# A change to a kernel

A Trainium2 kernel in raw Bass. Each change is traced through the code before it is run; then its result is given, and at the end why.

## The inputs

From the reference program:

~~~python
D_MODEL = 1024
BATCH = 1
SEQ = 256
DEPTH = 2
N_MIXERS = 3
HEAD_DIM = 64
N_HEADS = D_MODEL // HEAD_DIM
D_FF = 2816
RMS_EPS = 1e-6
ROPE_THETA = 10000.0
BLOCK_Q = 128
NEG = -1e30
NSA_GROUPS = 4
NSA_REP = N_HEADS // NSA_GROUPS
NSA_CMP_LEN = 32
NSA_CMP_STRIDE = 16
NSA_CMP_HIDDEN = 2 * HEAD_DIM
NSA_SLC_LEN = 64
NSA_TOPK = 16
NSA_WINDOW = 512
NSA_SLC_QBLOCK = 32
NSA_FORCE_BONUS = 1e4
SWA_KV_HEADS = 2
SWA_REP = N_HEADS // SWA_KV_HEADS
SWA_WINDOW = 128
FOX_HEADS = N_HEADS
N_A = len(range(0, DEPTH, N_MIXERS))
N_B = len(range(1, DEPTH, N_MIXERS))
N_C = len(range(2, DEPTH, N_MIXERS))
Q_WIDTH = N_HEADS * HEAD_DIM
NSA_KV_WIDTH = 3 * 2 * NSA_GROUPS * HEAD_DIM
NSA_IN = Q_WIDTH + NSA_KV_WIDTH + 3 * N_HEADS
SWA_IN = Q_WIDTH + 2 * SWA_KV_HEADS * HEAD_DIM
FOX_IN = 3 * FOX_HEADS * HEAD_DIM + FOX_HEADS
DEPTH_2 = 1
ATTN_HEADS = 8
ATTN_WIDTH = D_MODEL // 2
ATTN_HEAD_DIM = ATTN_WIDTH // ATTN_HEADS
MLSTM_HEADS = 4
MLSTM_WIDTH = D_MODEL - ATTN_WIDTH
def setup_inputs(seed=0):
    out = dict(first_inputs(seed))
    for name, value in second_inputs(seed + 1).items():
        if name != "x":
            out[name + "_2"] = value
    for name, value in third_inputs(seed + 2).items():
        if name != "x":
            out[name + "_3"] = value
    return out
def setup_inputs(seed=0):
    import zlib
    import numpy as np
    out = dict(_drawn_inputs(seed))
    spreads = {}
    factors = {'nsa_ck_pe': 2.844,
     'norm_gains_3': 4.643,
     'gla_w_gate_up_3': 3.509,
     'gla_b_gate_3': 8.0,
     'gla_head_norm_3': 8.0}
    for name, (base, spread) in spreads.items():
        noise = np.random.default_rng([zlib.crc32(name.encode()), seed]).standard_normal(out[name].shape)
        drawn = base * np.exp(spread * noise) if base else spread * noise
        out[name] = jnp.asarray(drawn.astype(out[name].dtype))
    for name, factor in factors.items():
        out[name] = (out[name] * factor).astype(out[name].dtype)
    return out
~~~

## The kernel

This version passes the check below. Parts that the changes do not touch are left out, as marked.

~~~python
from contextlib import ExitStack
import numpy as np
import concourse.bass as bass
from concourse import mybir
from concourse.alu_op_type import AluOpType as ALU
F32 = mybir.dt.float32
F32R = mybir.dt.float32r
U32 = mybir.dt.uint32
ACT = mybir.ActivationFunctionType
AX = mybir.AxisListType
P = 128
TOKENS = 256
TT = TOKENS // P
D = 1024
KC = D // P
HEAD = 64
HEADS = D // HEAD
# ... lines 18 to 21 left out
BLK = 512
# ... lines 23 to 37 left out
def constant_table():
    i = np.arange(P)
    row, col = i[:, None], i[None, :]
# ... lines 41 to 55 left out
    tok = np.arange(TOKENS).reshape(TT, P).T[:, :, None]
# ... lines 57 to 91 left out
def part_of(n):
    return slice(n * BLK, (n + 1) * BLK)
class Signal:
    def __init__(self, sem):
        self.sem, self.planned = sem, 0
    def plan(self, n):
        base = self.planned
        self.planned += n
        return base
def wait_all(eng, pairs):
    for sem, value in pairs:
        if value > 0:
            eng.wait_ge(sem, value)
class Core:
# ... lines 106 to 109 left out
        def sig(name):
            return Signal(ctx.enter_context(nc.semaphore(name)))
        def split(name, *shape):
            return ctx.enter_context(nc.sbuf_tensor(name, [P, *shape], F32R))
        self.sb, self.sig = sb, sig
# ... lines 115 to 118 left out
        self.feat_hi = split("feat_hi", KC, TOKENS)
        self.feat_lo = split("feat_lo", KC, TOKENS)
        self.in_hi = split("in_hi", RING, UNIT)
        self.in_lo = split("in_lo", RING, UNIT)
# ... lines 123 to 128 left out
        at = nc.sbuf_base
        self.proj = sb("proj", TT, PROJ_COLS)
# ... lines 131 to 137 left out
        at = nc.sbuf_base
        self.arena = sb("arena", ARENA)
# ... lines 140 to 146 left out
        at = nc.sbuf_base - 4 * 2 * KC * TOKENS
        self.before_r = placed("before_r", at, F32R, 2, P)
        self.ident_r = placed("ident_r", at + 4 * 2 * P, F32R, P)
        self.feat2_hi = placed("feat2_hi", at, F32R, KC, TOKENS)
        self.feat2_lo = placed("feat2_lo", at + 4 * KC * TOKENS, F32R, KC, TOKENS)
        self.duo = [ctx.enter_context(nc.psum_tensor(f"duo{i}", [P, 2, 512], F32)) for i in range(4)]
        self.bank = [self.duo[i // 2][:, i % 2, :] for i in range(8)]
# ... lines 154 to 164 left out
        self.turn_hi = sig("turn_hi")
        self.turn_lo = sig("turn_lo")
# ... lines 167 to 175 left out
        self.acc_read_act = sig("acc_read_act")
        self.acc_read_dve = sig("acc_read_dve")
# ... lines 178 to 194 left out
        self.turned = sig("turned")
# ... lines 196 to 202 left out
    def c(self, name, lo=0, hi=None):
        at, n = CONST_COLS[name]
        return self.const[:, at + lo:at + (n if hi is None else hi)]
    def stat(self, name, lo=0, n=TT):
        at = STAT_AT[name] + lo
# ... lines 208 to 210 left out
    def col(self, name, chunk, n=1):
        at, _ = COL_AT[name]
        return self.cols[:, at + chunk:at + chunk + n]
    def dve_link(self, dve, ins):
        self.dve_n += 1
        ins.then_inc(self.dve_step.sem, 1)
        dve.wait_ge(self.dve_step.sem, self.dve_n)
# ... lines 218 to 224 left out
        pool.wait_ge(self.pool_step.sem, self.pool_n)
class Stage:
    def __init__(self, core, before):
        self.k, self.before = core, before.done if before else []
        self.feeds = before
        self.done = self.before
# ... lines 231 to 236 stand in the diff
        pass
    def vector(self, dve):
        pass
    def gpsimd(self, pool):
        pass
    def sync(self, sp):
        pass
def split_hi(k, act, landed, used, hi_ready, raw, hi, g, m, n):
    s = g % RING
    act.wait_ge(landed[s].sem, m * (16 // RING) + 16 * (g // RING + 1))
    if not isinstance(m, int) or g + m >= RING:
        act.wait_ge(used.sem, m + g - RING + 1)
    act.copy(hi[:, s, 0:n], raw[:, s, 0:n]).then_inc(hi_ready.sem, 1)
def split_lo(k, dve, hi_ready, lo_ready, raw, hi, lo, g, m, n):
    s = g % RING
    dve.wait_ge(hi_ready.sem, m + g + 1)
    dve.tensor_tensor(lo[:, s, 0:n], raw[:, s, 0:n], hi[:, s, 0:n].bitcast(F32), ALU.subtract).then_inc(lo_ready.sem, 1)
def in_hi(k, act, g, m=0):
    split_hi(k, act, k.in_landed, k.in_used, k.in_hi_ready, k.ring_in, k.in_hi, g, m, UNIT)
def in_lo(k, dve, g, m=0):
    split_lo(k, dve, k.in_hi_ready, k.in_lo_ready, k.ring_in, k.in_hi, k.in_lo, g, m, UNIT)
def in_lo_half(k, dve, g, half):
# ... lines 259 to 262 left out
    ins = dve.tensor_tensor(k.in_lo[:, s, part], k.ring_in[:, s, part], k.in_hi[:, s, part].bitcast(F32), ALU.subtract)
# ... lines 264 to 266 left out
    def __init__(self, core, before):
        super().__init__(core, before)
        self.u0 = core.in_units
        self.done = []
    def scalar(self, act):
        for i in range(RING):
            in_hi(self.k, act, self.u0 + i)
    def vector(self, dve):
        for i in range(RING):
            in_lo(self.k, dve, self.u0 + i)
class Load(Stage):
    EARLY = P + TOKENS
    early_hi, early_lo = 0, 0
    def __init__(self, core, before=None):
        super().__init__(core, before)
        core.ident_landed.plan(32)
        core.consts_landed.plan(16)
        for half in core.x_landed:
            half.plan(16)
        self.done = [(core.ident_landed.sem, 32)]
# ... lines 287 to 304 left out
    def sync(self, sp):
# ... lines 306 to 309 left out
        for n in range(2):
            sp.dma_start(k.x[:, :, part_of(n)], k.dram["x"].rearrange("(t p) d -> p t d", p=P)[:, :, part_of(n)]).then_inc(k.x_landed[n].sem, 16)
class ConstWait(Stage):
    def __init__(self, core, before):
        super().__init__(core, before)
# ... lines 315 to 318 left out
    def scalar(self, act):
        self._wait(act)
    def vector(self, dve):
        self._wait(dve)
    def gpsimd(self, pool):
        self._wait(pool)
class Store(Stage):
    def __init__(self, core, before):
        super().__init__(core, before)
        self.stored = core.sig("stored")
    def sync(self, sp):
        k = self.k
        out = k.dram["out"].rearrange("(t p) d -> p t d", p=P)
        for i, (t, n) in enumerate(REGIONS):
            self.feeds.wait_x(sp, i + 1)
            sp.dma_start(out[:, t, part_of(n)], k.x[:, t, part_of(n)]).then_inc(self.stored.sem, 16)
        sp.wait_ge(self.stored.sem, 16 * len(REGIONS))
class Turn(Stage):
    def __init__(self, core, before, src, dst, chunks, scale=None, shift=None):
        super().__init__(core, before)
        self.src, self.dst, self.chunks, self.scale, self.shift = src, dst, chunks, scale, shift
        assert chunks % 2 == 0
        self.banks = chunks // 2
        self.t0 = core.turned.plan(self.banks)
        self.a0 = core.turn_read_act.plan((self.banks + 1) // 2)
        self.d0 = core.turn_read_dve.plan(self.banks // 2)
        self.done = [(core.turn_read_act.sem, self.a0 + (self.banks + 1) // 2),
                     (core.turn_read_dve.sem, self.d0 + self.banks // 2)]
    def tensor(self, pe):
        k = self.k
        wait_all(pe, self.before)
        for b in range(self.banks):
            if b >= 4:
                if b % 2 == 0:
                    pe.wait_ge(k.turn_read_act.sem, self.a0 + b // 2 - 1)
                else:
                    pe.wait_ge(k.turn_read_dve.sem, self.d0 + b // 2 - 1)
# ... lines 356 to 359 left out
            last.then_inc(k.turned.sem, 1)
    def _read(self, eng, is_act, b):
# ... lines 362 to 365 left out
        for j in range(2):
            c = 2 * b + j
            out, src = self.dst[:, c, :], k.bank[b % 4][:, j * TOKENS:(j + 1) * TOKENS]
# ... lines 369 to 378 left out
    def scalar(self, act):
        wait_all(act, self.before)
        for b in range(0, self.banks, 2):
            act.wait_ge(self.k.turned.sem, self.t0 + b + 1)
            self._read(act, True, b).then_inc(self.k.turn_read_act.sem, 1)
    def vector(self, dve):
        wait_all(dve, self.before)
        for b in range(1, self.banks, 2):
            dve.wait_ge(self.k.turned.sem, self.t0 + b + 1)
            self._read(dve, False, b).then_inc(self.k.turn_read_dve.sem, 1)
def feat_wait(pe, stage, c):
    each = stage.feeds.feat_each
    if each and c % each == 0:
        pe.wait_ge(stage.k.turn_lo.sem, stage.feeds.l0 + c // each + 1)
class Feed(Stage):
    def __init__(self, core, before, gain, after_ffn, for_silu=False, for_relu=False):
        super().__init__(core, before)
# ... lines 396 to 401 stand in the diff
        self.s0, self.q0 = core.squares_ready.plan(1), core.squares_dve_ready.plan(1)
        self.r0 = core.rstd_ready.plan(1)
        self.hr0 = core.half_rstd_ready.plan(int(for_silu))
        self.e0 = core.eps_scaled.plan(int(for_relu))
        self.done = [(core.turn_lo.sem, self.l0 + KC)]
    def home(self, c):
        k = self.k
        if self.after_ffn:
            return k.bank[4 + c][:, 0:TOKENS] if c < 4 else k.bank[c - 4][:, 0:TOKENS]
        return k.bank[c % 4][:, (c // 4) * TOKENS:(c // 4 + 1) * TOKENS]
    def turn(self, pe, half):
        k = self.k
        self.feeds.wait_x(pe, 2 * (half + 1))
        for c in range(4 * half, 4 * half + 4):
            if half and not self.after_ffn:
                pe.wait_ge(k.turn_lo.sem, self.l0 + c - 3)
            for t in range(TT):
                last = pe.transpose(self.home(c)[:, t * P:(t + 1) * P], k.x[:, t, c * P:(c + 1) * P], k.c("ident"))
            last.then_inc(k.turned.sem, 1)
    def hi(self, act, c):
        k = self.k
        act.wait_ge(k.turned.sem, self.t0 + c + 1)
        act.activation(self.feat_hi[:, c, :], self.home(c), ACT.Copy, scale=k.col(self.gain, c)).then_inc(k.turn_hi.sem, 1)
    def lo(self, dve, c):
        k = self.k
        dve.wait_ge(k.turn_hi.sem, self.h0 + c + 1)
        dve.scalar_tensor_tensor(self.feat_lo[:, c, :], self.home(c), k.col(self.gain, c), self.feat_hi[:, c, :].bitcast(F32),
                                 ALU.mult, ALU.subtract).then_inc(k.turn_lo.sem, 1)
    def scalar(self, act):
        k = self.k
        for c in range(self.feeds.early_hi, 4):
            self.hi(act, c)
        self.feeds.late_hi(act)
        for c in range(4, KC):
            self.hi(act, c)
        self.feeds.wait_x(act, 3)
        act.activation(k.y[:, 0, :], k.x[:, 0, :], ACT.Square, accum_out=k.stat("squares", 0, 1)).then_inc(k.squares_ready.sem, 1)
    def vector(self, dve):
        k = self.k
        for c in range(self.feeds.early_lo, KC):
            self.lo(dve, c)
        self.feeds.late_lo(dve)
        self.feeds.wait_x(dve, 4)
        dve.tensor_tensor_reduce(k.y[:, 1, :], k.x[:, 1, :], k.x[:, 1, :], 1.0, 0.0,
                                 ALU.mult, ALU.add, k.stat("squares", 1, 1)).then_inc(k.squares_dve_ready.sem, 1)
    def gpsimd(self, pool):
# ... lines 448 to 451 left out
        pool.tensor_tensor(k.stat("rstd"), k.stat("mean"), k.minus_half[:, 0:TT], ALU.pow).then_inc(k.rstd_ready.sem, 1)
        if self.for_silu:
            pool.wait_ge(k.rstd_ready.sem, self.r0 + 1)
            pool.tensor_scalar(k.stat("half_rstd"), k.stat("rstd"), 0.5, 0.0, ALU.mult, ALU.add).then_inc(k.half_rstd_ready.sem, 1)
# ... lines 456 to 458 left out
    def wait_rstd(self, eng):
        eng.wait_ge(self.k.rstd_ready.sem, self.r0 + 1)
    def rstd(self, t):
        return self.k.stat("rstd", t, 1)
class FeatTurn(Stage):
    def __init__(self, core, before, src, scale=None, shift=None):
        super().__init__(core, before)
        self.src, self.scale, self.shift = src, scale, shift
        self.banks = KC // 2
        self.feat_each = 2
        self.t0, self.h0, self.l0 = core.turned.plan(self.banks), core.turn_hi.plan(self.banks), core.turn_lo.plan(self.banks)
        self.done = [(core.turn_lo.sem, self.l0 + self.banks)]
    def tensor(self, pe):
        k = self.k
        wait_all(pe, self.before)
        for b in range(self.banks):
# ... lines 475 to 477 left out
            last.then_inc(k.turned.sem, 1)
    def scalar(self, act):
        k = self.k
        wait_all(act, self.before)
        for b in range(self.banks):
# ... lines 483 to 485 left out
            else:
                for c in (2 * b, 2 * b + 1):
                    out, src = k.feat_hi[:, c, :], k.bank[b][:, (c % 2) * TOKENS:(c % 2 + 1) * TOKENS]
# ... lines 489 to 493 left out
    def vector(self, dve):
        k = self.k
        wait_all(dve, self.before)
        for b in range(self.banks):
# ... lines 498 to 501 left out
            else:
                for c in (2 * b, 2 * b + 1):
                    out, src = k.feat_lo[:, c, :], k.bank[b][:, (c % 2) * TOKENS:(c % 2 + 1) * TOKENS]
# ... lines 505 to 512 left out
def feat_from(k, dve, value, lo_chunk, hi_chunk):
    hi, lo = k.feat_hi[:, lo_chunk:hi_chunk, :], k.feat_lo[:, lo_chunk:hi_chunk, :]
    k.dve_link(dve, dve.tensor_copy(hi, value))
    return dve.tensor_tensor(lo, value, hi.bitcast(F32), ALU.subtract)
class Rstd(Stage):
    def __init__(self, core, before, src, groups, width, out=None, row=None, row_home=None):
        super().__init__(core, before)
        self.row_home = row_home
        self.src, self.groups, self.width, self.out = src, groups, width, out
# ... lines 522 to 527 left out
        self.done = [(core.normed_dve.sem, self.n0 + groups)]
# ... lines 529 to 560 left out
    def vector(self, dve):
# ... lines 562 to 569 left out
        for g in range(self.groups):
            rstd = k.small[:, 16 + g:17 + g]
# ... lines 572 to 588 left out
        self.m0, self.f0 = core.mean_ready.plan(1), core.factor_ready.plan(1)
        self.l0 = core.row_landed.plan(16)
        self.x0 = core.x_ready.plan(4)
        self.done = [(core.x_ready.sem, self.x0 + 4)]
# ... lines 593 to 650 left out
class FeedForward(Stage):
    early_hi, early_lo = 0, 2
    def __init__(self, core, before, w_in, w_down, silu, how, free, last=False, gate=None):
        super().__init__(core, before)
        self.last, self.free, self.gate = last, free, gate
        self.w_in, self.w_down, self.silu, self.how = core.dram[w_in], core.dram[w_down], silu, how
# ... lines 657 to 660 left out
        self.feat_hi, self.feat_lo = (before.feat_hi, before.feat_lo) if isinstance(before, Feed) else (core.feat_hi, core.feat_lo)
        self.late_scale = silu and isinstance(before, Feed)
        self.u0, self.w0 = core.in_units, core.down_units
# ... lines 664 to 677 left out
    def acc(self, t, n):
        return self.k.bank[t * 2 + n][:]
# ... lines 680 to 718 left out
        hi, lo = k.in_hi[:, s, w], k.in_lo[:, s, w]
# ... lines 720 to 816 left out
    def _units(self, eng, split_in, split_down, use, after_two=None):
# ... lines 818 to 832 left out
    def scalar(self, act):
        k = self.k
        wait_all(act, self.free)
        self._units(act, in_hi, self._down_hi, self._activate, self.gate.scalar if self.gate else None)
        if self.how != "norm":
            in_hi(k, act, self.late)
    def _multiply(self, dve, m, j):
        k, n = self.k, TOKENS if self.silu else 2 * TOKENS
        up, whole, hi = k.bank[4 + j][:, 512 - n:512], k.act[:, j, 0:n], k.hid_hi[:, j, 0:n]
        if self.late_scale:
# ... lines 843 to 845 left out
            dve.wait_ge(k.in_used.sem, m + (self.u0 + j + 1))
# ... lines 847 to 854 left out
        dve.tensor_tensor(k.hid_lo[:, j, 0:n], whole, hi.bitcast(F32), ALU.subtract).then_inc(k.hid_ready.sem, 1)
    def _diagonals(self, dve):
        k = self.k
        self.feeds.wait_rstd(dve)
        for t in range(TT):
            dve.tensor_scalar(self.diagonal[:, t, :], k.c("ident"), self.feeds.rstd(t), None, ALU.mult).then_inc(k.diagonal_ready.sem, 1)
    def _residual(self, dve, i):
        k, (t, n) = self.k, REGIONS[i]
        x, acc = k.x[:, t, part_of(n)], self.acc(t, n)
# ... lines 864 to 869 left out
    def vector(self, dve):
# ... lines 871 to 875 left out
        if self.how == "half_rstd":
            dve.wait_ge(k.half_rstd_ready.sem, self.feeds.hr0 + 1)
        else:
            self.gate.wait_row(dve)
# ... lines 880 to 884 left out
                    self.follow.lo(dve, c)
            self._residual(dve, i)
        if not self.follow:
            in_lo(k, dve, self.late)
def gated_add(k, dve, acc, t, n):
    part = part_of(n)
    k.dve_link(dve, dve.tensor_tensor(k.y[:, t, part], acc, k.row[:, part], ALU.mult))
# ... lines 892 to 917 stand in the diff
    def wait_acc(self, eng, t, b):
        if t == 0:
            eng.wait_ge(self.k.acc_ready.sem, self.ar0 + b + 1)
        else:
            eng.wait_ge(self.k.in_used.sem, self.u0 + 2 * b + 2)
    def wait_region(self, eng, i):
        t, n = REGIONS[i]
# ... lines 925 to 927 left out
    def late_hi(self, act):
        in_hi(self.k, act, self.late)
    def late_lo(self, dve):
        in_lo(self.k, dve, self.late)
    def sync(self, sp):
        k = self.k
        for b, (lo, hi) in enumerate(self.blocks):
            for h in range(2):
                g = self.u0 + 2 * b + h
                s = g % RING
                if g >= RING:
                    sp.wait_ge(k.in_lo_ready.sem, g - RING + 1)
                sp.dma_start(k.ring_in[:, s, :].rearrange("p (c n) -> p c n", c=4)[:, :, 0:hi - lo],
                             self.w[h * BLK:(h + 1) * BLK, lo:hi].rearrange("(c p) n -> p c n", p=P)).then_inc(k.in_landed[s].sem, 16)
    def tensor(self, pe):
        k = self.k
        if not self.feeds.feat_each:
# ... lines 945 to 952 stand in the diff
                pe.wait_ge(k.in_lo_ready.sem, g + 1)
                w_hi = k.in_hi[:, s, :].rearrange("p (c n) -> p c n", c=4)[:, :, 0:hi - lo]
                w_lo = k.in_lo[:, s, :].rearrange("p (c n) -> p c n", c=4)[:, :, 0:hi - lo]
                for t in range(TT):
                    out = self.acc(t, b)
                    for c in range(4):
# ... lines 959 to 976 stand in the diff
                self.gate.tensor(pe)
    def scalar(self, act):
        k = self.k
        scale = self.feeds if isinstance(self.feeds, Feed) else None
        if not isinstance(self.feeds, Feed):
            wait_all(act, self.before)
        for b, (lo, hi) in enumerate(self.blocks):
            if b == 1 and self.how == "add" and self.follow:
                for c in range(self.early_hi):
                    self.follow.hi(act, c)
            in_hi(k, act, self.u0 + 2 * b + 2)
            if self.how == "store":
# ... lines 989 to 991 left out
                out = self.dst[:, 0, lo:hi]
# ... lines 993 to 996 left out
                last.then_inc(k.acc_read_act.sem, 1)
# ... lines 998 to 1012 left out
    def vector(self, dve):
        k = self.k
        scale = self.feeds if isinstance(self.feeds, Feed) else None
# ... lines 1016 to 1019 left out
        for b, (lo, hi) in enumerate(self.blocks):
# ... lines 1021 to 1024 left out
            if self.how == "store":
# ... lines 1026 to 1033 left out
                last.then_inc(k.acc_read_dve.sem, 1)
# ... lines 1035 to 1054 left out
        self.done = [(core.rope_done.sem, self.r0 + self.dsts)]
# ... lines 1056 to 1064 left out
        for t, at, q, _, heads in self._views():
# ... lines 1066 to 1073 left out
        for t, at, q, _, heads in self._views():
# ... lines 1075 to 1078 left out
        for t, at, q, dsts, heads in self._views():
# ... lines 1080 to 1083 left out
    def __init__(self, q, k, v, gate=None):
        self.q, self.k, self.v, self.gate = q, k, v, gate
class Attention(Stage):
    def __init__(self, core, before, groups, mask, at, out, sinks=None, opener=None):
# ... lines 1088 to 1104 left out
        self.done = [(k.att_out.sem, self.out0 + len(groups))]
# ... lines 1106 to 1109 left out
        bank = k.bank[j % 2]
# ... lines 1111 to 1125 left out
        bank = k.bank[4 + g % 2]
# ... lines 1127 to 1131 left out
        pT, lo = self.pT[j % 2], slot * HEAD
# ... lines 1133 to 1151 left out
        for t, lo, hi in ((0, 0, P), (1, P, 3 * P)):
# ... lines 1153 to 1155 left out
        scale = HEAD ** -0.5
# ... lines 1157 to 1188 left out
        scale = HEAD ** -0.5
# ... lines 1190 to 1208 left out
class StickBreaking(Stage):
# ... lines 1210 to 1221 left out
        self.feat_each = 1
        self.z0, self.ab0, self.lg0 = k.sb_scored.plan(n), k.sb_abs.plan(n), k.sb_logs.plan(n)
        self.sp0, self.sum0, self.w0 = k.sb_softplus.plan(n), k.sb_sums.plan(n), k.sb_weights.plan(n)
        self.pv0, self.h0, self.l0 = k.sb_valued.plan(n), k.turn_hi.plan(n), k.turn_lo.plan(n)
        self.c0 = k.sb_consts.plan(2)
        self.done = [(k.turn_lo.sem, self.l0 + n)]
# ... lines 1228 to 1231 left out
        bank = [k.bank[2 * (i % 3) + odd] for odd in range(2)]
# ... lines 1233 to 1252 left out
        bank, w = k.bank[6 + i % 2], self.w[i % 2]
# ... lines 1254 to 1259 left out
    def tensor(self, pe):
# ... lines 1261 to 1263 left out
        for step in range(n + 2):
# ... lines 1265 to 1271 left out
            if step >= 2:
                pe.wait_ge(k.sb_weights.sem, self.w0 + step - 1)
                if step >= 4:
                    pe.wait_ge(k.turn_lo.sem, self.l0 + step - 3)
                self._values(pe, step - 2)
    def scalar(self, act):
        k, n = self.k, self.n
        wait_all(act, self.before)
        act.copy(k.ident_r[:], k.c("ident")).then_inc(k.sb_consts.sem, 1)
        act.copy(k.before_r[:], k.c("beforeadd").unsqueeze(1).broadcast_to([P, 2, P])).then_inc(k.sb_consts.sem, 1)
        act.preload_act_table_set("natural_log_exp_and_others")
        for step in range(n + 3):
# ... lines 1284 to 1289 left out
            if step >= 3:
                i = step - 3
                act.wait_ge(k.sb_valued.sem, self.pv0 + i + 1)
                act.copy(k.feat_hi[:, i, :], k.bank[6 + i % 2][:, 0:TOKENS]).then_inc(k.turn_hi.sem, 1)
# ... lines 1294 to 1298 left out
    def vector(self, dve):
        k, n = self.k, self.n
        wait_all(dve, self.before)
        for step in range(n + 3):
# ... lines 1303 to 1308 left out
            if step < n:
                dve.wait_ge(k.sb_scored.sem, self.z0 + step + 1)
                if step >= 2:
                    dve.wait_ge(k.sb_softplus.sem, self.sp0 + step - 1)
                dve.tensor_scalar(self.e[step % 2].bitcast(U32), self._pair(step).bitcast(U32), 0x7FFFFFFF, None, ALU.bitwise_and).then_inc(k.sb_abs.sem, 1)
            if step >= 3:
                i = step - 3
# ... lines 1316 to 1341 stand in the diff
        self.out, self.a, self.b, self.silu = out, a, b, silu
        self.s0 = core.silu_ready.plan(TT if silu else 0)
        self.d0 = core.product_done.plan(TT)
        self.done = [(core.product_done.sem, self.d0 + TT)]
    def scalar(self, act):
        if self.silu:
            wait_all(act, self.before)
            for t in range(TT):
                act.activation(self.a(t), self.a(t), ACT.Silu).then_inc(self.k.silu_ready.sem, 1)
    def vector(self, dve):
        wait_all(dve, self.before)
        for t in range(TT):
            if self.silu:
                dve.wait_ge(self.k.silu_ready.sem, self.s0 + t + 1)
            dve.tensor_tensor(self.out(t), self.a(t), self.b(t), ALU.mult).then_inc(self.k.product_done.sem, 1)
def heads_view(k, at, chunks):
    return k.arena[:, at:at + chunks * TOKENS].rearrange("p (c n) -> p c n", c=chunks)
def o_to_x(core, before, w_out, how):
    turn = FeatTurn(core, before, lambda t, c: core.y[:, t, c * P:(c + 1) * P])
    return [turn, Linear(core, turn, w_out, how)]
def stick_breaking(core, before, w_qkv, w_o):
    k = core
    proj = Linear(k, before, w_qkv, "store", dst=k.proj)
    qk = heads_view(k, 0, 16)
    turn = Turn(k, proj, lambda t, c: k.proj[:, t, c * P:(c + 1) * P], qk, 16,
                scale=lambda c: HEAD ** -0.5 if c < KC else 1.0)
    rows = lambda h: slice((h % 2) * HEAD, (h % 2 + 1) * HEAD)
    att = StickBreaking(k, turn, lambda h: qk[rows(h), h // 2, :], lambda h: qk[rows(h), KC + h // 2, :],
                        lambda h, t: k.proj[:, t, 2 * D + h * HEAD:2 * D + (h + 1) * HEAD], 16 * TOKENS)
# ... lines 1371 to 1382 stand in the diff
    sinks = Sinks(k, proj, 18000)
    kd = k.arena[:, 10000:10000 + 512].rearrange("p (t g two d) -> p t g two d", t=TT, g=2, two=2)
    view = lambda lo, n: (lambda t: k.proj[:, t, lo:lo + n * HEAD].rearrange("p (n d) -> p n d", d=HEAD))
    rope = Rope(k, sinks, [(view(0, 16), [view(0, 16)], 16),
                           (view(D, 2), [lambda t: kd[:, t, :, 0, :], lambda t: kd[:, t, :, 1, :]], 2)], 11000)
    qk = heads_view(k, 0, 10)
    turn = Turn(k, rope, lambda t, c: k.proj[:, t, c * P:(c + 1) * P] if c < KC
                else kd[:, t, c - KC, :, :].rearrange("p two d -> p (two d)"), qk, 10)
    rows = lambda h: slice((h % 2) * HEAD, (h % 2 + 1) * HEAD)
    def job(h):
        g = h // 8
        return Job(lambda t: qk[rows(h), h // 2, t * P:(t + 1) * P], lambda lo, hi: qk[rows(h), KC + g, lo:hi],
                   lambda t: k.proj[:, t, D + 128 + g * HEAD:D + 128 + (g + 1) * HEAD])
    att = Attention(k, turn, [[(s, job(4 * g + s)) for s in range(4)] for g in range(4)], "window", 2560, k.y,
                    sinks=lambda j, neg: sinks.minus(j) if neg else sinks.plain(j))
    return [proj, sinks, rope, turn, att] + o_to_x(k, att, "swa_w_out", "add")
class Sinks(Stage):
    def __init__(self, core, before, at):
        super().__init__(core, before)
        self.s = core.arena[:, at:at + 32]
        self.l0 = core.row_landed.plan(16)
        self.n0 = core.sinks_ready.plan(1)
        self.done = self.before + [(core.sinks_ready.sem, self.n0 + 1)]
# ... lines 1406 to 1409 left out
    def gpsimd(self, pool):
# ... lines 1411 to 1413 left out
        pool.wait_ge(k.row_landed.sem, self.l0 + 16)
        pool.tensor_scalar(self.s[:, 16:32], self.s[:, 0:16], -1.0, None, ALU.mult).then_inc(k.sinks_ready.sem, 1)
def more_signals(k):
# ... lines 1417 to 1445 left out
    k.cmp_keys = k.sig("cmp_keys")
    k.cmp_keys_read = k.sig("cmp_keys_read")
    k.cmp_scored = k.sig("cmp_scored")
    k.cmp_probs_in = k.sig("cmp_probs_in")
    k.cmp_probs = k.sig("cmp_probs")
    k.cmp_turned = k.sig("cmp_turned")
# ... lines 1452 to 1458 stand in the diff
class Gates(Stage):
    def __init__(self, core, before, at):
        super().__init__(core, before)
        self.g = core.arena[:, at:at + TT * 48].rearrange("p (t n) -> p t n", t=TT)
        self.e0 = core.gate_exp.plan(1)
        self.d0 = core.gates_ready.plan(1)
        self.done = self.before + [(core.gates_ready.sem, self.d0 + 1)]
    def scalar(self, act):
        wait_all(act, self.before)
        act.activation(self.g[:], self.k.proj[:, :, 2560:2608], ACT.Exp, scale=-1.0).then_inc(self.k.gate_exp.sem, 1)
    def vector(self, dve):
        k = self.k
        dve.wait_ge(k.gate_exp.sem, self.e0 + 1)
        k.dve_link(dve, dve.tensor_scalar(self.g[:], self.g[:], 1.0, None, ALU.add))
        dve.reciprocal(self.g[:], self.g[:]).then_inc(k.gates_ready.sem, 1)
class Compress(Stage):
    def __init__(self, core, before, q, kT, vT, gates, at):
# ... lines 1476 to 1494 left out
        self.turned = self.w1[0].rearrange("p l h -> p (l h)")[:, 0:8 * P].rearrange("p (t g n) -> p t g n", t=TT, g=4)
# ... lines 1496 to 1508 left out
        self.done = [(k.cmp_turned_read.sem, self.tr0 + 2)]
# ... lines 1510 to 1552 left out
    def scalar(self, act):
        k = self.k
        wait_all(act, self.before)
        act.wait_ge(k.cmp_gelu.sem, self.gelu0 + 1)
        act.activation(self.hid[2], self.hid[1], ACT.Exp, scale=-2.0 * float(np.sqrt(2.0 / np.pi))).then_inc(k.cmp_act.sem, 1)
        act.wait_ge(k.cmp_probs_in.sem, self.pi0 + 1)
        act.activation(self.s, self.s, ACT.Exp).then_inc(k.cmp_act.sem, 1)
    def vector(self, dve):
        k, n = self.k, CMP_N
        wait_all(dve, self.before)
        for i, src in enumerate((self.kT, self.vT)):
# ... lines 1564 to 1590 left out
        half = HEADS // 2 * n
        for t in range(TT):
            for odd in range(2):
                mask = k.c("cmpadd", t * n, (t + 1) * n).unsqueeze(1).broadcast_to([P, HEADS // 2, n])
                src = k.bank[4 + odd][:, t * half:(t + 1) * half].rearrange("p (h n) -> p h n", n=n)
                ins = dve.scalar_tensor_tensor(s3[:, t * HEADS + odd:(t + 1) * HEADS:2, :], src, HEAD ** -0.5, mask, ALU.mult, ALU.add)
# ... lines 1597 to 1604 left out
        for t in range(TT):
            ok = k.c("cmp01", t * n, (t + 1) * n).unsqueeze(1).broadcast_to([P, HEADS, n])
            v = s3[:, t * HEADS:(t + 1) * HEADS, :]
            ins = dve.tensor_tensor(v, v, ok, ALU.mult)
# ... lines 1609 to 1621 left out
def nsa(core, before, spread):
    k = core
    proj = Linear(k, before, "nsa_w_in", "store", dst=k.proj, spread=spread)
# ... lines 1625 to 1633 left out
    T = heads_view(k, 0, 24)
    turn = Turn(k, twice, lambda t, c: k.proj[:, t, c * P:(c + 1) * P] if c < KC
# ... lines 1636 to 1638 left out
    at = 6144 + 4096 + 256 + 2048 + 480 + 2 + 60 + 1024 + 1024 + 480 + 128
# ... lines 1640 to 1648 left out
    def __init__(self, core, before, src, dst):
        super().__init__(core, before)
        self.src, self.dst = src, dst
        self.d0 = core.copies_done.plan(4)
        self.done = self.before + [(core.copies_done.sem, self.d0 + 4)]
    def scalar(self, act):
        wait_all(act, self.before)
        for t in range(TT):
            for i in range(2):
                act.copy(self.dst(t, i), self.src(t)).then_inc(self.k.copies_done.sem, 1)
# ... lines 1659 to 1668 left out
        self.spread = k.sig("mod_spread")
# ... lines 1670 to 1676 left out
    def __init__(self, core, before, mod, branch):
        super().__init__(core, before)
        self.mod, self.branch = mod, branch
        self.l0 = mod.loads
        mod.loads += 27
        self.s0 = mod.summed.plan(1)
# ... lines 1683 to 1716 left out
class ModSpread:
    def __init__(self, core, mod, branch, gain):
        self.k, self.mod, self.branch, self.gain = core, mod, branch, gain
        self.p0 = mod.spread.plan(1)
        mod.kept.plan(3)
# ... lines 1722 to 1732 left out
    def scalar(self, act):
        k, mod, b = self.k, self.mod, self.branch
        act.wait_ge(mod.spread.sem, b + 1)
        r = slice(32 * b, 32 * b + 1)
        half = 1.0 if b == 1 else 0.5
        for n in range(2):
            act.activation(mod.gate_rows[r, n * BLK:(n + 1) * BLK], k.bank[1 + n][r, :], ACT.Copy, bias=half, scale=half).then_inc(mod.kept.sem, 1)
    def vector(self, dve):
        k, mod, b = self.k, self.mod, self.branch
        dve.wait_ge(mod.spread.sem, b + 1)
        dve.tensor_copy(mod.columns[:, 3 * b, :], k.bank[0][:, 0:KC])
        dve.scalar_tensor_tensor(mod.columns[:, 3 * b + 1, :], k.bank[0][:, KC:2 * KC], 1.0, k.col(self.gain, 0, KC),
                                 ALU.add, ALU.mult).then_inc(mod.kept.sem, 1)
class GateRow:
    def __init__(self, core, mod, branch, banks):
        self.k, self.mod, self.branch, self.banks = core, mod, branch, banks
        self.p0 = core.gate_spread.plan(1)
        self.d0 = core.gate_row.plan(2)
# ... lines 1751 to 1757 left out
    def scalar(self, act):
        k = self.k
        act.wait_ge(k.gate_spread.sem, self.p0 + 1)
        for n in range(2):
            act.copy(k.row[:, n * BLK:(n + 1) * BLK], k.bank[self.banks[n]][:]).then_inc(k.gate_row.sem, 1)
    def wait_row(self, eng):
        eng.wait_ge(self.k.gate_row.sem, self.d0 + 2)
class Mlstm(Stage):
# ... lines 1766 to 1778 left out
        self.conv = take(4 * n).rearrange("p (c n) -> p c n", c=4)
# ... lines 1780 to 1794 left out
        self.gated = k.sig("m_gated").sem
# ... lines 1796 to 1808 left out
        self.rstd = k.sig("m_rstd").sem
        self.mean = k.sig("m_mean").sem
        self.done = [(self.normed, 1)]
# ... lines 1812 to 1821 left out
    def tensor(self, pe):
# ... lines 1823 to 1847 left out
        for h in range(4):
            if h:
                pe.wait_ge(self.weighted, h)
            spread = k.c("rowsel", h * P, (h + 1) * P)[0:4, :]
# ... lines 1852 to 1886 left out
    def vector(self, dve):
# ... lines 1888 to 1893 left out
        for tap, back in ((2, 1), (1, 2), (0, 3)):
            for c in range(4):
                acc = self.conv[:, c, back:n]
# ... lines 1897 to 1961 left out
    def __init__(self, core, before, hT, conv, zT):
        super().__init__(core, before)
        self.aT, self.hT, self.conv, self.zT = hT[:, 0:4, :], hT[:, 4:8, :], conv, zT
        self.s0 = core.silu_ready.plan(1)
        self.d0 = core.product_done.plan(1)
        self.done = self.before + [(core.product_done.sem, self.d0 + 1)]
    def scalar(self, act):
        wait_all(act, self.before)
        act.activation(self.zT, self.zT, ACT.Silu).then_inc(self.k.silu_ready.sem, 1)
# ... lines 1971 to 1980 left out
def hybrid(core, before, spread, gate):
    k = core
    proj = Linear(k, before, "w_in_2", "store", dst=k.proj, spread=spread, gate=gate)
    T = heads_view(k, 0, 16)
    cols = [0, 128, 256, 384, 512, 640, 768, 896] + [1536 + i * P for i in range(8)]
    turn = Turn(k, proj, lambda t, c: k.proj[:, t, cols[c]:cols[c] + P], T, 16)
# ... lines 1987 to 1992 left out
    half = lambda g: k.y[:, g, 0:512]
    rs = Rstd(k, lstm, half, TT, 512, out=half)
    hT = heads_view(k, 0, KC)
    gain = lambda c: k.col("attn_norm_2", c) if c < 4 else k.col("mlstm_norm_2", c - 4)
    back = Turn(k, rs, lambda t, c: k.y[:, t, c * P:(c + 1) * P], hT, KC, scale=gain)
    out = MlstmOut(k, back, hT, lstm.conv, T[:, 12:16, :])
    last = Linear(k, out, "w_out_2", "row")
    last.row_from = gate
# ... lines 2001 to 2014 left out
        self.gate = take(4 * n).rearrange("p (h n) -> p h n", h=4)
# ... lines 2016 to 2028 left out
        self.gated = k.sig("g_gated").sem
# ... lines 2030 to 2041 left out
        self.done = [(self.out_read, 4)]
# ... lines 2043 to 2098 left out
        k.act_link(act, act.activation(e, e, ACT.Exp, scale=-1.0))
# ... lines 2100 to 2152 left out
def gla(core, before):
    k = core
    proj = Linear(k, before, "gla_w_in_3", "store", dst=k.proj)
    T = heads_view(k, 0, 8)
    turn = Turn(k, proj, lambda t, c: k.proj[:, t, c * P:(c + 1) * P], T, 8, scale=lambda c: P ** -0.5 if c < 4 else 1.0)
# ... lines 2158 to 2160 left out
    prod = Product(k, rs, lambda t: k.y[:, t, :], lambda t: k.proj[:, t, 2 * D:3 * D], lambda t: k.y[:, t, :], silu=True)
    back = FeatTurn(k, prod, lambda t, c: k.y[:, t, c * P:(c + 1) * P], scale=lambda c: k.col("gla_head_norm_3", c))
    return [proj, turn, att, rs, prod, back, Linear(k, back, "gla_w_o_3", "norm")]
def network(core):
# ... lines 2165 to 2168 left out
    def glu(plan, name, free, after_ffn, norm, part=None):
        feed = Feed(k, plan[-1], norm, after_ffn, for_silu=True)
# ... lines 2171 to 2178 left out
    for l, mixer in enumerate((nsa, swa)):
# ... lines 2180 to 2182 left out
        feed = Feed(k, plan[-2] if l == 0 else plan[-1], f"mix_norm{l}", True)
# ... lines 2184 to 2187 left out
    gate = [GateRow(k, mod, 0, (6, 7)), GateRow(k, mod, 1, (0, 1)), GateRow(k, mod, 2, (6, 7))]
# ... lines 2189 to 2199 left out
    for i in range(4):
        feed = Feed(k, plan[-1], f"norm_gains_3_{i}0", True)
# ... lines 2202 to 2206 left out
        feed = Feed(k, plan[-1], f"norm_gains_3_{i}2", False, for_relu=True)
# ... lines 2208 to 2305 left out
~~~

## The check

Each version is built for the chip and then run in the instruction-level simulator with its race detector on. The run must end, and the outputs must be finite and agree with the reference within bounds. A version can fail by a data race, a semaphore race, a deadlock, NaN or inf, wrong values, a read of memory that it has not written, or a refusal by the build. The simulator fills memory that was never written with NaN and refuses most reads of bytes that still belong to an earlier tile. The race detector takes semaphore waits and drains, with what follows from them, as order. Queue order serves between TensorE's matmuls and transposes, except in the row-tile case below; on another engine it does not order a compute instruction's write after an earlier compute instruction's read, whatever the distance. It also counts as data races, when nothing orders them, two engines on one PSUM bank and 32-partition quadrant, reads included; two matmuls from different row tiles of one tiling mode into one bank and quadrant; and two Pool instructions in which different Q7 cores both read or both write the same 16 partitions, the cores being counted from each operand's start partition. A wait on an engine's compute instruction covers its earlier compute instructions. Most reads of SBUF or PSUM bytes last written under another tensor's name are refused, padding included.

## Change 1, to the kernel above

~~~diff
--- before.py
+++ after.py
@@ -231,6 +231,8 @@
         self.tile0_done = None
         self.follow = None
         self.feat_each = 0
+        self.turns_late = False
+        self.feat_hi, self.feat_lo = core.feat_hi, core.feat_lo
     def tensor(self, pe):
         pass
     def scalar(self, act):
@@ -396,6 +398,7 @@
         self.gain, self.after_ffn, self.for_silu, self.for_relu = gain, after_ffn, for_silu, for_relu
         before.follow = self
         self.feat_each = 1
+        self.turns_late = True
         spare = isinstance(before, Linear)
         self.feat_hi, self.feat_lo = (core.feat2_hi, core.feat2_lo) if spare else (core.feat_hi, core.feat_lo)
         self.t0, self.h0, self.l0 = core.turned.plan(KC), core.turn_hi.plan(KC), core.turn_lo.plan(KC)
@@ -892,26 +895,35 @@
     return dve.tensor_tensor(k.x[:, t, part], k.x[:, t, part], k.y[:, t, part], ALU.add)
 class Linear(Stage):
     early_hi, early_lo = 4, 4
-    def __init__(self, core, before, w, how, dst=None, spread=None, gate=None):
+    def __init__(self, core, before, w, how, dst=None, spread=None, gate=None, order=None):
         super().__init__(core, before)
+        self.feat_hi, self.feat_lo = before.feat_hi, before.feat_lo
         self.w, self.how, self.dst, self.spread, self.gate = core.dram[w], how, dst, spread, gate
         n = self.w.shape[1]
-        self.blocks = [(lo, min(lo + BLK, n)) for lo in range(0, n, BLK)]
+        self.blocks = [(lo, min(lo + BLK, n)) for lo in order or range(0, n, BLK)]
         nb = len(self.blocks)
         self.u0 = core.in_units
         core.in_units += 2 * nb
         self.late = self.u0 + 2 * nb + 1
         self.ar0 = core.acc_ready.plan(nb)
         if how == "store":
-            self.ra0 = core.acc_read_act.plan(nb)
-            self.rd0 = core.acc_read_dve.plan(nb)
-            self.done = [(core.acc_read_act.sem, self.ra0 + nb), (core.acc_read_dve.sem, self.rd0 + nb)]
+            self.ra0, self.rd0 = core.acc_read_act.planned, core.acc_read_dve.planned
+            self.plan_reads(nb)
+            self.done = [(core.acc_read_act.sem, core.acc_read_act.planned), (core.acc_read_dve.sem, core.acc_read_dve.planned)]
         else:
             assert nb == 2
             if how != "norm":
                 self.x0 = core.x_ready.plan(4)
                 self.done = [(core.x_ready.sem, self.x0 + 4)]
                 self.tile0_done = [(core.x_ready.sem, self.x0 + 3)]
+    def plan_reads(self, nb):
+        self.k.acc_read_act.plan(nb)
+        self.k.acc_read_dve.plan(nb)
+    def wait_read(self, pe, b):
+        pe.wait_ge(self.k.acc_read_act.sem, self.ra0 + b + 1)
+        pe.wait_ge(self.k.acc_read_dve.sem, self.rd0 + b + 1)
+    def mid(self, pe, b):
+        pass
     def acc(self, t, b):
         lo, hi = self.blocks[b]
         return self.k.bank[4 + (b % 2) * 2 + t][:, 0:hi - lo]
@@ -945,8 +957,7 @@
             wait_all(pe, self.before)
         for b, (lo, hi) in enumerate(self.blocks):
             if b >= 2:
-                pe.wait_ge(k.acc_read_act.sem, self.ra0 + b - 1)
-                pe.wait_ge(k.acc_read_dve.sem, self.rd0 + b - 1)
+                self.wait_read(pe, b - 2)
             for h in range(2):
                 g = self.u0 + 2 * b + h
                 s = g % RING
@@ -959,18 +970,20 @@
                         if b == 0 and t == 0:
                             feat_wait(pe, self, 4 * h + c)
                         tok = slice(t * P, (t + 1) * P)
-                        f_hi, f_lo = k.feat_hi[:, 4 * h + c, tok], k.feat_lo[:, 4 * h + c, tok]
+                        f_hi, f_lo = self.feat_hi[:, 4 * h + c, tok], self.feat_lo[:, 4 * h + c, tok]
                         pe.matmul(out, f_hi, w_hi[:, c, :], start=(h == 0 and c == 0), stop=False)
                         pe.matmul(out, f_hi, w_lo[:, c, :], start=False, stop=False)
                         last = pe.matmul(out, f_lo, w_hi[:, c, :], start=False, stop=(h == 1 and c == 3))
                     if h == 1 and t == 0:
                         last.then_inc(k.acc_ready.sem, 1)
                     if h == 0 and t == 0:
-                        if b == 0 and isinstance(self.feeds, Feed):
+                        if b == 0 and self.feeds.turns_late:
                             self.feeds.turn(pe, 1)
                         if b == 1 and self.how == "add" and self.follow:
                             self.follow.turn(pe, 0)
                 last.then_inc(k.in_used.sem, 1)
+                if h == 0:
+                    self.mid(pe, b)
             if b == 0 and self.spread:
                 self.spread.tensor(pe)
             if b == 2 and self.gate:
@@ -1316,26 +1329,126 @@
                 dve.wait_ge(k.turn_hi.sem, self.h0 + i + 1)
                 dve.tensor_tensor(k.feat_lo[:, i, :], k.bank[6 + i % 2][:, 0:TOKENS], k.feat_hi[:, i, :].bitcast(F32),
                                   ALU.subtract).then_inc(k.turn_lo.sem, 1)
-class ShortConv(Stage):
-    def __init__(self, core, before, bT, hT, at):
+class ConvIn(Linear):
+    ORDER = [D, 2 * D, D + BLK, 2 * D + BLK, 0, BLK]
+    def __init__(self, core, before, w):
+        super().__init__(core, before, w, "store", dst=core.proj, order=self.ORDER)
+        k = core
+        self.taps = k.arena[:, 0:KC * TOKENS].rearrange("p (c n) -> p c n", c=KC)
+        self.t0, self.h0, self.l0 = k.turned.plan(2 * KC), k.turn_hi.plan(KC), k.turn_lo.plan(KC)
+        self.f0, self.p0, self.g0 = k.conv_first.plan(KC), k.conv_tap.plan(2 * KC), k.conv_gated.plan(KC)
+    def plan_reads(self, nb):
+        self.k.acc_read_act.plan(4)
+        self.k.acc_read_dve.plan(8)
+    def wait_read(self, pe, b):
+        k = self.k
+        pe.wait_ge(k.acc_read_act.sem, self.ra0 + (1, 1, 2, 2)[b])
+        pe.wait_ge(k.acc_read_dve.sem, self.rd0 + (1, 3, 4, 6)[b])
+    def home(self, c):
+        return self.k.bank[c // 2][:, c % 2 * TOKENS:(c % 2 + 1) * TOKENS]
+    def mid(self, pe, b):
+        k = self.k
+        if b in (2, 4):
+            half = b // 4
+            pe.wait_ge(k.acc_read_dve.sem, self.rd0 + 3 * half + 3)
+            self.turn_half(pe, half, lambda t, c: k.y[:, t, c * P:(c + 1) * P])
+        if b == 5:
+            pe.wait_ge(k.conv_tap.sem, self.p0 + KC)
+            pe.wait_ge(k.acc_read_act.sem, self.ra0 + 3)
+            pe.wait_ge(k.acc_read_dve.sem, self.rd0 + 7)
+            self.turn_half(pe, 0, lambda t, c: k.proj[:, t, c * P:(c + 1) * P])
+    def turn_half(self, pe, half, src):
+        for c in range(4 * half, 4 * half + 4):
+            for t in range(TT):
+                last = pe.transpose(self.home(c)[:, t * P:(t + 1) * P], src(t, c), self.k.c("ident"))
+            last.then_inc(self.k.turned.sem, 1)
+    def turn_last(self, pe):
+        k = self.k
+        pe.wait_ge(k.conv_tap.sem, self.p0 + 2 * KC)
+        pe.wait_ge(k.acc_read_act.sem, self.ra0 + 4)
+        pe.wait_ge(k.acc_read_dve.sem, self.rd0 + 8)
+        self.turn_half(pe, 1, lambda t, c: k.proj[:, t, c * P:(c + 1) * P])
+    def scalar(self, act):
+        k = self.k
+        for b, (lo, hi) in enumerate(self.blocks):
+            in_hi(k, act, self.u0 + 2 * b + 2)
+            if b not in (1, 3):
+                if b == 0:
+                    self.feeds.wait_rstd(act)
+                self.wait_acc(act, 0, b)
+                act.activation(self.dst[:, 0, lo:hi], self.acc(0, b), ACT.Copy, scale=self.feeds.rstd(0)).then_inc(k.acc_read_act.sem, 1)
+            in_hi(k, act, self.u0 + 2 * b + 3)
+            if b in (2, 4):
+                self._first_taps(act, b // 4)
+        self.feature_hi(act, 0)
+    def _first_taps(self, act, half):
+        k = self.k
+        for c in range(4 * half, 4 * half + 4):
+            act.wait_ge(k.turned.sem, self.t0 + c // 2 * 2 + 2)
+            act.activation(self.taps[:, c, :], self.home(c), ACT.Copy, scale=k.col("conv_w_3_2", c)).then_inc(k.conv_first.sem, 1)
+    def feature_hi(self, act, half):
+        k = self.k
+        for c in range(4 * half, 4 * half + 4):
+            act.wait_ge(k.conv_gated.sem, self.g0 + c + 1)
+            act.copy(k.feat2_hi[:, c, :], self.taps[:, c, :]).then_inc(k.turn_hi.sem, 1)
+    def vector(self, dve):
+        k = self.k
+        for b, (lo, hi) in enumerate(self.blocks):
+            in_lo(k, dve, self.u0 + 2 * b + 2)
+            if b == 0:
+                self.feeds.wait_rstd(dve)
+            if b in (1, 3):
+                half = b // 2
+                dve.wait_ge(k.acc_read_act.sem, self.ra0 + half + 1)
+                dve.wait_ge(k.acc_read_dve.sem, self.rd0 + 3 * half + 1)
+                for t in range(TT):
+                    self.wait_acc(dve, t, b)
+                    dve.scalar_tensor_tensor(k.y[:, t, part_of(half)], self.acc(t, b), self.feeds.rstd(t), self.dst[:, t, lo - D:hi - D],
+                                             ALU.mult, ALU.mult).then_inc(k.acc_read_dve.sem, 1)
+            else:
+                self.wait_acc(dve, 1, b)
+                dve.tensor_scalar(self.dst[:, 1, lo:hi], self.acc(1, b), self.feeds.rstd(1), None, ALU.mult).then_inc(k.acc_read_dve.sem, 1)
+            in_lo(k, dve, self.u0 + 2 * b + 3)
+            if b in (2, 4):
+                self._later_taps(dve, b // 4)
+        self.feature_lo(dve, 0)
+    def _later_taps(self, dve, half):
+        k, n = self.k, TOKENS
+        for tap, back in ((1, 1), (0, 2)):
+            for c in range(4 * half, 4 * half + 4):
+                if tap:
+                    dve.wait_ge(k.conv_first.sem, self.f0 + c // 2 * 2 + 2)
+                else:
+                    dve.wait_ge(k.conv_tap.sem, self.p0 + KC * half + c % 4 + 1)
+                out = self.taps[:, c, back:n]
+                dve.scalar_tensor_tensor(out, self.home(c)[:, 0:n - back], k.col(f"conv_w_3_{tap}", c), out,
+                                         ALU.mult, ALU.add).then_inc(k.conv_tap.sem, 1)
+    def feature_lo(self, dve, half):
+        k = self.k
+        gated = lambda c: self.taps[:, c, :]
+        mine = range(4 * half, 4 * half + 4)
+        dve.wait_ge(k.conv_tap.sem, self.p0 + KC * (half + 1))
+        for i in range(5):
+            if i < 4:
+                c = mine[i]
+                dve.wait_ge(k.turned.sem, self.t0 + KC + c // 2 * 2 + 2)
+                dve.tensor_tensor(gated(c), gated(c), self.home(c), ALU.mult).then_inc(k.conv_gated.sem, 1)
+            if i:
+                c = mine[i - 1]
+                dve.wait_ge(k.turn_hi.sem, self.h0 + c + 1)
+                dve.tensor_tensor(k.feat2_lo[:, c, :], gated(c), k.feat2_hi[:, c, :].bitcast(F32), ALU.subtract).then_inc(k.turn_lo.sem, 1)
+class ConvFeed(Stage):
+    def __init__(self, core, before):
         super().__init__(core, before)
-        self.bT, self.hT = bT, hT
-        self.acc = core.arena[:, at:at + KC * TOKENS].rearrange("p (c n) -> p c n", c=KC)
-        self.d0 = core.conv_done.plan(1)
-        self.done = [(core.conv_done.sem, self.d0 + 1)]
+        self.feat_each, self.turns_late, self.l0 = 1, True, before.l0
+        self.feat_hi, self.feat_lo = core.feat2_hi, core.feat2_lo
+        self.done = [(core.turn_lo.sem, self.l0 + KC)]
+    def turn(self, pe, half):
+        self.feeds.turn_last(pe)
+    def scalar(self, act):
+        self.feeds.feature_hi(act, 1)
     def vector(self, dve):
-        k, n = self.k, TOKENS
-        wait_all(dve, self.before)
-        for c in range(KC):
-            last = dve.tensor_scalar(self.acc[:, c, :], self.hT[:, c, :], k.col("conv_w_3_2", c), None, ALU.mult)
-        k.dve_link(dve, last)
-        for tap, back in ((1, 1), (0, 2)):
-            for c in range(KC):
-                acc = self.acc[:, c, back:n]
-                last = dve.scalar_tensor_tensor(acc, self.hT[:, c, 0:n - back], k.col(f"conv_w_3_{tap}", c), acc, ALU.mult, ALU.add)
-            k.dve_link(dve, last)
-        k.dve_link(dve, dve.tensor_tensor(self.acc[:], self.acc[:], self.bT, ALU.mult))
-        feat_from(k, dve, self.acc[:], 0, KC).then_inc(k.conv_done.sem, 1)
+        self.feeds.feature_lo(dve, 1)
 class Product(Stage):
     def __init__(self, core, before, out, a, b, silu=False):
         super().__init__(core, before)
@@ -1371,12 +1484,9 @@
     return [proj, turn, att, Linear(k, att, w_o, "norm")]
 def short_conv(core, before):
     k = core
-    proj = Linear(k, before, "conv_w_in_3", "store", dst=k.proj)
-    prod = Product(k, proj, lambda t: k.y[:, t, :], lambda t: k.proj[:, t, D:2 * D], lambda t: k.proj[:, t, 2 * D:3 * D])
-    bh = heads_view(k, 0, 16)
-    turn = Turn(k, prod, lambda t, c: k.proj[:, t, c * P:(c + 1) * P] if c < KC else k.y[:, t, (c - KC) * P:(c - KC + 1) * P], bh, 16)
-    conv = ShortConv(k, turn, bh[:, 0:KC, :], bh[:, KC:16, :], 16 * TOKENS)
-    return [proj, prod, turn, conv, Linear(k, conv, "conv_w_out_3", "norm")]
+    proj = ConvIn(k, before, "conv_w_in_3")
+    feed = ConvFeed(k, proj)
+    return [proj, feed, Linear(k, feed, "conv_w_out_3", "norm")]
 def swa(core, before, spread):
     k = core
     proj = Linear(k, before, "swa_w_in", "store", dst=k.proj, spread=spread)
@@ -1452,7 +1562,9 @@
     k.cmp_turned_read = k.sig("cmp_turned_read")
     k.gate_spread = k.sig("gate_spread")
     k.gate_row = k.sig("gate_row")
-    k.conv_done = k.sig("conv_done")
+    k.conv_first = k.sig("conv_first")
+    k.conv_tap = k.sig("conv_tap")
+    k.conv_gated = k.sig("conv_gated")
     k.silu_ready = k.sig("silu_ready")
     k.product_done = k.sig("product_done")
     k.sinks_ready = k.sig("sinks_ready")
~~~

### Trace

1. The hunks in order.
 - `Stage` gains `turns_late` and `feat_hi/feat_lo`, by default `core.feat_hi/lo`. `Feed` sets `turns_late = True`.
 - `Linear` takes `order`, inherits features from `before`, and splits out `plan_reads`, `wait_read` and `mid`. Its PE loop reads `self.feat_*` and turns late on the flag.
 - `ShortConv` goes. `ConvIn` and `ConvFeed` come, using banks 0-3 and 4-7, y, proj, arena 0:2048, feat2, and the semaphores turned, turn_hi, turn_lo, acc_read_*, conv_first, conv_tap and conv_gated.
 - `short_conv` becomes three stages. `conv_done` is replaced by three signals.

2. Do other Linears change? `ra0` and `rd0` are taken from `planned` before `plan_reads(nb)`, so they keep their values. `wait_read(pe, b - 2)` gives ra0+b-1 as before. A Feed picks feat2 only when `isinstance(before, Linear)`. The printed mixer feeds follow non-Linear stages or an FFN, so those Linears still read core.feat. Same behaviour.

3. Read counts in ConvIn. Blocks b=0..5 start at 1024, 2048, 1536, 2560, 0, 512. ACT increments at b=0,2,4,5, giving 1,2,3,4. DVE gives 1 at b=0, 3 at b=1, 4 at b=2, 6 at b=3, 7 at b=4, 8 at b=5. The plans of 4 and 8 agree. The `wait_read` tables (1,1,2,2) and (1,3,4,6) are exactly the counts after blocks 0..3, so banks 4/5 and 6/7 are free before reuse.

4. The product. At b=1, DVE reads proj 2048-1024=1024:1536, written by b=0: ACT t=0 (`ra0 + half + 1` = +1) and DVE t=1 (`rd0 + 3*half + 1` = +1). At b=3 it reads 1536:2048 with +2 and +4, which are b=2's increments. Both halves are waited on by semaphore. The operands are one PSUM tensor, one SBUF tensor and a [P,1] scalar, which is legal. y was scratch for Feed's squares. DVE passed `wait_rstd` at b=0. The Pool lines that wait for the squares are left out, but rstd is computed from them.

5. First turn. PE at b=2 after h=0 waits for rd0+3, both y writes of part 0, then writes banks 0 and 1 (c=0..3). Were these banks still read as Feed's home? Feed's c=4..7 lie in banks 0..3, and PE passed `feat_wait` up to c=7 (turn_lo l0+8) in block 0, covering the `hi` and `lo` reads. At b=4, rd0+6 covers y part 1, and banks 2 and 3 are written.

6. ACT and DVE on one bank. ACT waits t0+2 for c=0,1 and t0+4 for c=2,3, so both chunks in a bank are transposed. DVE waits f0+2 for c=0,1, so ACT has finished both reads of bank 0 before DVE starts. When ACT reads bank 1, DVE can only be in bank 0. The half 1 values are t0+6, t0+8 and f0+6, f0+8. The Trainium skill's PSUM page counts read against read as a collision too. These pair waits answer it.

7. Same-engine order on taps. Tap 1 of c increments conv_tap to 1..4 (half 1: 9..12). Tap 0 waits p0+8*half+c%4+1, its own chunk's tap-1 write, so the in-place update has a semaphore between. The gated multiply waits p0+8 or p0+16. DVE's `feat2_lo` read of gated waits turn_hi, which ACT raised after conv_gated, so DVE's own write is covered.

8. Second turn. PE at b=5 waits p0+8 (all DVE half-0 reads of banks 0/1, behind ACT's), ra0+3 and rd0+7 (block 4 = proj 0:512), then writes banks 0/1. turned reaches t0+12. `feature_lo` waits t0+8+2 for c=0 and t0+8+4 for c=3. `turn_last` waits p0+16, ra0+4, rd0+8 and writes banks 2/3, reaching t0+16, the planned 16.

9. Is there a cycle? RING's value is left out; the units already split on entry suggest 2, the tightest case.
 - PE at mid(2) waits for DVE's block 1. DVE before that needs in_lo(u0+4), whose ACT half needs in_used u0+3, raised at b=1 h=0. Free.
 - DVE `_later_taps(0)` follows block 2 and needs ACT's first taps, which need turns already issued at mid(2). PE's block 3 uses units u0+6 and u0+7, split before the taps.
 - mid(4) needs block 3's products, reached after in_lo(u0+8), which ACT gives after its taps.
 - mid(5) needs block 4 plus the half-0 taps, all before `_later_taps(1)`. Unit u0+11 is split before those taps too.
 - Block 5 splits u0+12 and u0+13, the output Linear's first two units. PE then runs h=0, t=0 on turn_lo l0+1..4 from `feature_lo(0)`, then calls `self.feeds.turn(pe, 1)`, so `turn_last`. Only then does DVE's `feature_lo(1)` need it.
 - ACT in the output Linear waits for l0+8 before in_hi of its third unit. PE needs only the first two for block 0. No cycle.

10. Output Linear's accumulators. Banks 4/5 were last read at b=4 (ra0+3, rd0+7, waited in mid(5)); banks 6/7 at b=5 (ra0+4, rd0+8, waited in `turn_last` before its b=1). Ordered.

11. Memory under names. taps is arena 0:2048, wholly written by ACT before DVE reads. feat2 occupies the last 4096 words of the arena. Elsewhere the arena reaches column 18032, so feat2 starts far above 2048. feat2_hi and feat2_lo are both written before PE's `feat_wait`. Does an FFN buffer share feat2? Its placement is left out, but an FFN fed by a spare Feed reads feat2 while running. Earlier arena users finished before turned could advance. The FFN's `free` argument is in left-out lines; `ConvFeed.done`, turn_lo l0+8, does cover the last taps reads and last proj transposes.

12. Values. taps = w2·h, plus w1 shifted by 1, plus w0 shifted by 2, times b, as in the removed stage. Chunks c=0..3 of y come from part 0, and token order follows t. Scaling by rstd is applied in both the proj copy and the product. The arithmetic is the old one.

13. Builder side. Two more semaphores net; the total cannot be formed here. `self.k` exists when the overridden `plan_reads` runs, because `Stage.__init__` runs first.

14. Weighing: no fault was found. The riskiest access is PE's overwrite of banks 0/1 at mid(5) while DVE convolves there; `pe.wait_ge(k.conv_tap.sem, self.p0 + KC)` closes it. Remaining doubt lies in the left-out `free` lines and arena placements. The forecast is that it passes.

Verdict before the run: it passes the check (chance of passing: 82 in 100).

### Result

The version passed the check.

## Why change 1 passed

A near version failed with a data race:

~~~text
PsumBankConflict: PSUM bank conflict (core 0): DVE READ(duo0) and the earlier Activation READ(duo0) both use PSUM bank 0, partitions 0-31, and nothing orders them: the earlier instruction is Activation instruction #960 and engine DVE is only synchronized with Activation instructions through #959.
Prior Instruction I-10272 : ACT Activation wait:S[turned]>=131 out=[dt.float32@arena_set+256:[[18432, 128], [1, 256]]] in=[dt.float32@duo0_set+256:[[1024, 128], [1, 256]], 0, dt.float32@cols_set+185:[[244, 128], [1, 1]], 0] func=ActivationFunctionType.Copy  update:S[conv_first]++1
[cut]
~~~

From that version to this one:

~~~diff
--- before.py
+++ after.py
@@ -1385,5 +1385,5 @@
         k = self.k
         for c in range(4 * half, 4 * half + 4):
-            act.wait_ge(k.turned.sem, self.t0 + c + 1)
+            act.wait_ge(k.turned.sem, self.t0 + c // 2 * 2 + 2)
             act.activation(self.taps[:, c, :], self.home(c), ACT.Copy, scale=k.col("conv_w_3_2", c)).then_inc(k.conv_first.sem, 1)
     def feature_hi(self, act, half):
@@ -1418,5 +1418,5 @@
             for c in range(4 * half, 4 * half + 4):
                 if tap:
-                    dve.wait_ge(k.conv_first.sem, self.f0 + c + 1)
+                    dve.wait_ge(k.conv_first.sem, self.f0 + c // 2 * 2 + 2)
                 else:
                     dve.wait_ge(k.conv_tap.sem, self.p0 + KC * half + c % 4 + 1)
@@ -1432,5 +1432,5 @@
             if i < 4:
                 c = mine[i]
-                dve.wait_ge(k.turned.sem, self.t0 + KC + c + 1)
+                dve.wait_ge(k.turned.sem, self.t0 + KC + c // 2 * 2 + 2)
                 dve.tensor_tensor(gated(c), gated(c), self.home(c), ALU.mult).then_inc(k.conv_gated.sem, 1)
             if i:
~~~

The place where it could most easily have broken is a PSUM bank that holds two chunks: `home(c)` gives `bank[c // 2]`, so chunks 0 and 1 share bank 0. PE fills it, ACT scales out of it, then DVE convolves and multiplies out of it. Waits counted per chunk protect the bytes but not the bank.

The line that keeps it right is `dve.wait_ge(k.conv_first.sem, self.f0 + c // 2 * 2 + 2)`: for c = 0 it asks for f0+2, so both ACT reads of the bank have finished. The near version asked for `self.f0 + c + 1`, which is f0+1. Its message shows the gap: Activation #960 writes `arena_set+256`, chunk 1, from bank 0, while DVE is synchronized only through #959, likely chunk 0's read. The DVE instruction is not printed; it is likely the first tap on chunk 0.

The two `turned` waits apply the same rounding against PE: ACT at t0+2, and DVE at t0+8+2, start only after both chunks of the bank are transposed. No run shows those two alone.

The rule comes from the message and the PSUM page alike: two engines on one bank and quadrant must be ordered, reads against reads included.

On a chip. No chip run of this version is shown, and a pass in the simulator leaves that open.

The trace in hindsight. The forecast was right. Step 6 decided it: ACT waits t0+2 and DVE waits f0+2 for both chunks of bank 0, recounted and correct, with t0+6, t0+8, f0+6 and f0+8 for the second half. Step 8 gives t0+10 and t0+12 for the multiply correctly but does not say that in half 1 the rounding keeps DVE off a bank PE is still filling. Step 14 ranks the overwrite in `mid(5)` as riskiest, while the near version broke at step 6's place. Step 2 rested partly on unseen plan lines, step 9 took RING as 2 by inference, and step 11 left `free` and the placements open. The pass settles these for the check, the net two semaphores of step 13 included.

To carry over. When a change lets PE, ACT and DVE hand over chunks that share a PSUM bank, check that any two engines' accesses to that bank and quadrant are ordered, not only those to the chunk being read; two readers on different engines need this as well.
